# A change to a kernel

A Trainium2 kernel in Tile. Each change is traced through the code before it is run; then its result is given, and at the end why.

## The inputs

From the reference program:

~~~python
D_MODEL = 1024
BATCH = 1
SEQ = 512
DEPTH = 2
GRID_W = 64
CTX_LEN = 256
RET_HEADS = 4
RET_QK_DIM = 64
RET_V_DIM = 128
RET_CHUNK = 128
ATT_HEADS = 4
ATT_KV_HEADS = 2
ATT_HEAD_DIM = 128
ATT_BLOCK = 128
ROPE_THETA = 10000.0
POOL_WINDOWS = (2, 4, 8, 16)
POOL_GROUP_DIM = 128
N_BRANCH = 3
BRANCH_WIDTH = 512
FFN_DIM = 3584
N_EXPERTS = 8
TOP_K = 2
NORM_EPS = 1e-6
GN_EPS = 1e-5
RET_QK_WIDTH = RET_HEADS * RET_QK_DIM
RET_WIDTH = RET_HEADS * RET_V_DIM
ATT_Q_WIDTH = ATT_HEADS * ATT_HEAD_DIM
ATT_KV_WIDTH = ATT_KV_HEADS * ATT_HEAD_DIM
POOL_WIDTH = len(POOL_WINDOWS) * POOL_GROUP_DIM
IN_SPLITS = (RET_QK_WIDTH, RET_QK_WIDTH, RET_WIDTH, RET_WIDTH, ATT_Q_WIDTH, ATT_KV_WIDTH, ATT_KV_WIDTH, POOL_WIDTH, N_BRANCH * D_MODEL)
IN_WIDTH = sum(IN_SPLITS)
kernel_name = 'hybrid_retention_gqa_pool_moe_dit'
~~~

The reference program's inputs, by name, type and shape:

~~~text
x: float32 [1, 512, 1024]
c: float32 [1, 1024]
ctx: float32 [1, 256, 1024]
c_ctx: float32 [1024]
w_ada: float32 [2, 1024, 6144]
b_ada: float32 [2, 6144]
norm_mix: float32 [2, 1024]
norm_ffn: float32 [2, 1024]
w_in: float32 [2, 1024, 6144]
ret_decay: float32 [2, 2, 4]
ret_gn: float32 [2, 512]
attn_qn: float32 [2, 128]
attn_kn: float32 [2, 128]
pool_w: float32 [2, 4, 128, 128]
pool_scale: float32 [2, 512]
w_branch: float32 [2, 3, 512, 1024]
w_out: float32 [2, 1024, 1024]
ffn_w1: float32 [1, 1024, 3584]
ffn_w3: float32 [1, 1024, 3584]
ffn_w2: float32 [1, 3584, 1024]
moe_router: float32 [1, 1024, 8]
moe_router_b: float32 [1, 8]
moe_w1: float32 [1, 8, 1024, 3584]
moe_w3: float32 [1, 8, 1024, 3584]
moe_w2: float32 [1, 8, 3584, 1024]
final_norm: float32 [1024]
~~~

## The kernel

This version passes the check below. Parts that the changes do not touch are left out, as marked.

~~~python
import math
from contextlib import ExitStack
import numpy as np
import concourse.bass as bass
import concourse.tile as tile
from concourse import mybir
from concourse.bass import ds
from concourse._compat import with_exitstack
F32 = mybir.dt.float32
F32R = mybir.dt.float32r
BF = mybir.dt.bfloat16
I32 = mybir.dt.int32
U32 = mybir.dt.uint32
AF = mybir.ActivationFunctionType
OP = mybir.AluOpType
AX = mybir.AxisListType
PSUM = bass.MemoryType.PSUM
DRAM = bass.MemoryType.DRAM
D = 1024
L = 512
C = 256
T0 = L + C
KT = D // 128
F = 3584
FT = F // 128
NE = 8
EPS = 1e-6
# ... lines 28 to 31 left out
class Stream:
    def __init__(self, tc, raws, raw_bufs):
        self.nc, self.raws, self.raw_bufs = tc.nc, raws, raw_bufs
        self.items, self.halves, self.tiles = [], [], {}
# ... lines 36 to 38 left out
    def add(self, src, views):
# ... lines 40 to 58 left out
                t = self.raws[self.n_dma % len(self.raws)].tile([128, 2048], F32, name="raw")
# ... lines 60 to 72 left out
            hi = self.pool.tile([128, 1024], F32R, name="wh")
            lo = self.pool.tile([128, 1024], F32R, name="wl")
# ... lines 75 to 89 left out
def tile_backbone(
# ... lines 91 to 94 left out
    moe_w1, moe_w3, moe_w2, final_norm, tab, out, dbg=None,
):
    nc = tc.nc
    V, A, PE, G, SY = nc.vector, nc.scalar, nc.tensor, nc.gpsimd, nc.sync
    consts = ctx.enter_context(tc.tile_pool(name="consts", bufs=1, reuse_waits="tile"))
    rawp = ctx.enter_context(tc.tile_pool(name="rawp", bufs=2, reuse_waits="tile"))
    small = ctx.enter_context(tc.tile_pool(name="small", bufs=2, reuse_waits="tile"))
    vp = ctx.enter_context(tc.tile_pool(name="vecs", bufs=1, reuse_waits="tile"))
    dram = ctx.enter_context(tc.tile_pool(name="dram", bufs=1, space=DRAM, reuse_waits="tile"))
    def dump(name, ap):
        if dbg is not None and name in dbg:
# ... lines 106 to 113 left out
    def ada_sum(li, j, nv):
        acc = {}
        def use(h):
            def fn(raw):
                if h == 0:
                    acc["t"] = st["adap"].tile([128, 2, 512], F32, name="acc")
# ... lines 120 to 147 left out
    lcp = lc0.enter_context(tc.tile_pool(name="lcp", bufs=1, reuse_waits="tile"))
    diff = lcp.tile([128, 896], F32, name="diff")
    G.iota(diff, pattern=[[1, 896]], base=-384, channel_multiplier=-1, allow_small_or_imprecise_dtypes=True)
    V.tensor_scalar(ident, diff[:, 384:512], 0.0, None, op0=OP.is_equal)
    idp1 = lcp.tile([128, 128], F32, name="idp1")
    V.tensor_scalar(idp1, ident, 1.0, None, op0=OP.add)
# ... lines 154 to 158 left out
    def rsqrt(out_ap, v, n, make=None):
        def tl(nm, dt):
            return make() if make else small.tile([128, n], dt, name=f"rs_{nm}{n}")
        s = tl("s", I32).bitcast(I32)
        V.tensor_scalar(s, v.bitcast(I32), 1, None, op0=OP.logical_shift_right)
        s2 = s if make else tl("t", I32)
        V.tensor_scalar(s2, s, -1, magic, op0=OP.mult, op1=OP.add)
        vh = v if make else tl("v", F32)
        V.tensor_scalar(vh, v, -0.5, None, op0=OP.mult)
        r = s2.bitcast(F32)
        if make:
            a = make()
        for it in range(3):
            if not make:
                a = tl("a", F32)
            V.tensor_mul(a, r, r)
            V.tensor_mul(a, a, vh)
            r1 = out_ap if it == 2 else r if make else tl("r", F32)
            V.scalar_tensor_tensor(r1, a, 1.5, r, op0=OP.add, op1=OP.mult)
            r = r1
    def split(hi, lo, src):
        A.activation(hi, src, AF.Copy)
        V.tensor_sub(lo, src, hi)
# ... lines 182 to 207 left out
    g2b = vp.tile([128, D], F32, name="g2b")
# ... lines 209 to 230 left out
    def ada_sum_unit(li, j, nv):
        def fn(hs):
            acc = hs[1]
# ... lines 234 to 245 left out
    class Mixer:
# ... lines 247 to 361 left out
        def retention(self):
            li, T, mt = self.li, self.T, st["mt"]
            for pr in range(2):
# ... lines 365 to 382 left out
                for h in (2 * pr, 2 * pr + 1):
# ... lines 384 to 416 left out
                    prev = None
                    def scores(kts, q0, q1):
# ... lines 419 to 425 left out
                        for j, kt in enumerate(kts):
# ... lines 427 to 436 left out
                            got.append((sh, sl))
                        return got
                    def values(po, kts, s, n, first, last):
                        for j, kt in enumerate(kts):
                            sh, sl = s[j]
                            PE.matmul(po[:, :n], vh[:, kt], sh[:, :n], start=first and j == 0, stop=False)
                            PE.matmul(po[:, :n], vh[:, kt], sl[:, :n], start=False, stop=False)
                            PE.matmul(po[:, :n], vl[:, kt], sh[:, :n], start=False, stop=last and j == len(kts) - 1)
                    pairs = [(0, 1), (2, 3), (4, 5)]
                    for i, kts in enumerate(pairs):
                        if prev:
                            values(o, pairs[i - 1], prev, L, i == 1, False)
                        prev = scores(kts, 0, L)
                        yield
                    values(o, pairs[2], prev, L, False, True)
                    oT = mt([128, T], F32, "f3")
                    sq = mt([128, T], F32, "f3")
                    A.activation(oT[:, :L], o, AF.Copy)
                    A.activation(sq[:, :L], o, AF.Square)
                    if li == 0:
# ... lines 457 to 460 left out
                        A.activation(oT[:, L:], p[:, 0, :C], AF.Copy)
                        A.activation(sq[:, L:], p[:, 0, :C], AF.Square)
# ... lines 463 to 470 left out
                    V.scalar_tensor_tensor(y[:, :T], oT[:, :T], gnh[li][:, h:h + 1], self.raw.pop(f"rg{h}"), op0=OP.mult, op1=OP.mult)
                    G.dma_start(st["ysp", li][0][h], y[:, :T])
                    yield
            load_y(li, self, 0)
        def attention(self):
            li, T, mt = self.li, self.T, st["mt"]
            kT, vt = {}, {}
            for kv in range(2):
                yield from self.wait(f"sak{kv}", f"av{kv}")
                p = self.to_tokens(self.raw.pop(f"av{kv}"), 6)
                vh = mt([128, 6, 128], F32R, "avh")
                vl = mt([128, 6, 128], F32R, "avl")
                split(vh, vl, p)
# ... lines 484 to 486 left out
                t = self.raw.pop(f"ak{kv}")
# ... lines 488 to 490 left out
                self.rope(t, st["rope_a"], lambda s, x, hi=hi, lo=lo: split(hi[:, s], lo[:, s], x), True)
                kT[kv] = (hi, lo)
                yield
                for h in (2 * kv, 2 * kv + 1):
# ... lines 495 to 498 left out
                    self.rope(self.raw.pop(f"aq{h}"), st["rope_a"], lambda s, x: split(qh[:, s], ql[:, s], x), li == 0)
                    y = mt([128, T], F32, "yt")
                    yield
                    def probs(t):
# ... lines 503 to 506 left out
                        ts = slice(128 * t, 128 * t + 128)
                        for j in range(n // w):
                            ks = slice(k0 + j * w, k0 + j * w + w)
# ... lines 510 to 519 left out
                        A.activation(P[:, :n].rearrange("p (a b) -> p a b", b=w), pv, AF.Exp, bias=nb, scale=rs[:, t:t + 1], accum_out=sm)
# ... lines 521 to 524 left out
                    def turn(pn, ph, pl, j):
                        P, n = pn
                        p = self.to_tokens(P, n)
                        for i in range(n // 2):
                            split(ph[i][:, :, 128 * j:128 * j + 128], pl[i][:, :, 128 * j:128 * j + 128], p[:, 2 * i:2 * i + 2])
                    def weigh(ph, pl, t0):
                        kts = range(6) if t0 < 4 else range(4, 6)
                        p = st["s2"].tile([128, 2, 512], F32, name="s2")
                        for i, kt in enumerate(kts):
                            o = p[:, 0, :256]
                            PE.matmul(o, vt[kv][0][:, kt], ph[i // 2][:, i % 2], start=(i == 0), stop=False)
                            PE.matmul(o, vt[kv][0][:, kt], pl[i // 2][:, i % 2], start=False, stop=False)
                            PE.matmul(o, vt[kv][1][:, kt], ph[i // 2][:, i % 2], start=False, stop=(i == len(kts) - 1))
                        A.activation(y[:, 128 * t0:128 * t0 + 256], p[:, 0, :256], AF.Copy)
                    todo = [t for t in self.tiles]
                    prev, pend = None, None
                    for t in todo:
                        if pend:
                            weigh(*pend)
                            pend = None
                        if prev is not None:
                            if (t - 1) % 2 == 0:
                                pt = [[mt([128, 2, 256], F32R, n) for _ in range(3)] for n in ("pth", "ptl")]
                            turn(prev, *pt, (t - 1) % 2)
                            if (t - 1) % 2:
                                pend = (*pt, t - 2)
                        prev = probs(t)
                        yield
                    turn(prev, *pt, 1)
                    yield
                    weigh(*pt, todo[-1] - 1)
                    G.dma_start(st["ysp", li][1][h], y[:, :T])
                    yield
        def pooling(self):
            li, T, mt = self.li, self.T, st["mt"]
            for g, w in enumerate(WINS):
                yield from self.wait(f"u{g}")
                u = self.raw.pop(f"u{g}")
                if g == 0:
                    pw = mt([128, 4, 128], F32, "pw")
                    SY.dma_start(pw, pool_w[li].rearrange("g c d -> c g d"))
                    pwh = mt([128, 4, 128], F32R, "pwh")
                    pwl = mt([128, 4, 128], F32R, "pwl")
                    split(pwh, pwl, pw)
# ... lines 569 to 589 left out
                split(dh[:, :T], dl[:, :T], d[:, :T])
# ... lines 591 to 593 left out
                for j, (c0, c1) in enumerate(self.chunks):
# ... lines 595 to 598 left out
                    A.activation(y[:, c0:c1], o, AF.Copy, scale=vec[li][:, R_PS + g:R_PS + g + 1])
                G.dma_start(st["ysp", li][2][g], y[:, :T])
# ... lines 601 to 603 left out
    def load_y(li, m, b):
        st["yr"] = st["my"].tile([128, 4, m.T], F32, name="yr")
        G.dma_start(st["yr"], st["ysp", li][b].rearrange("h p t -> p h t"))
    def merge_units(li, m):
# ... lines 608 to 610 left out
        for b in range(3):
            for mq in range(2):
                ws.add(w_branch[li, b].rearrange("(k p) m -> p k m", p=128)[:, :, 512 * mq:512 * mq + 512], V_BR)
                for hf in range(2):
                    def fn(hs, b=b, mq=mq, hf=hf):
                        (wh, wl), = hs
                        mg = st["mg"]
                        if mq == 0 and hf == 0:
                            st["yh"] = [mg.tile([128, T], F32R, name="yh", bufs=5) for _ in range(4)]
                            st["yl"] = [mg.tile([128, T], F32R, name="yl", bufs=5) for _ in range(4)]
                            for k in range(4):
                                split(st["yh"][k], st["yl"][k], st["yr"][:, k])
# ... lines 623 to 625 left out
                        for q in range(2):
                            mt = 4 * mq + 2 * hf + q
                            gt = mg.tile([128, T], F32, name="gt", bufs=3)
                            SY.dma_start(gt, st["gsp", li][8 * b + mt])
                            for c0, c1 in chunks:
                                p = st["mm"].tile([128, 512], F32, name="mm")
                                pv = p[:, :c1 - c0]
                                for k in range(4):
                                    w0 = slice(128 * q, 128 * q + 128)
                                    PE.matmul(pv, wh[:, k, w0], yh[k][:, c0:c1], start=(k == 0), stop=False)
                                    PE.matmul(pv, wh[:, k, w0], yl[k][:, c0:c1], start=False, stop=False)
                                    PE.matmul(pv, wl[:, k, w0], yh[k][:, c0:c1], start=False, stop=(k == 3))
                                mixed = st["mixed"]
                                if b == 0:
                                    V.scalar_tensor_tensor(mixed[:, mt, c0:c1], gt[:, c0:c1], 1.0, pv, op0=OP.add, op1=OP.mult)
                                else:
                                    V.scalar_tensor_tensor(gt[:, c0:c1], gt[:, c0:c1], 1.0, pv, op0=OP.add, op1=OP.mult)
                                    (G if b == 1 else V).tensor_add(mixed[:, mt, c0:c1], mixed[:, mt, c0:c1], gt[:, c0:c1])
                            if b == 2:
                                A.activation(st["hh"][:, mt, :T], mixed[:, mt, :T], AF.Copy, scale=0.5)
                                V.scalar_tensor_tensor(st["hl"][:, mt, :T], mixed[:, mt, :T], 0.5, st["hh"][:, mt, :T], op0=OP.mult, op1=OP.subtract)
                    unit(ph, 1, fn)
    def out_units(li, m):
# ... lines 649 to 651 left out
        def part(mt, i):
            c0, c1, s = parts[i]
            wh, wl = kept[mt]
            p = st["mm"].tile([128, 512], F32, name="mm")
            pv = p[:, :c1 - c0]
            for k in range(KT):
                PE.matmul(pv, wh[:, k], st["hh"][:, k, c0:c1], start=(k == 0), stop=False)
                PE.matmul(pv, wh[:, k], st["hl"][:, k, c0:c1], start=False, stop=False)
                PE.matmul(pv, wl[:, k], st["hh"][:, k, c0:c1], start=False, stop=(k == KT - 1))
            xt = xv(mt, c0, c1)
            V.scalar_tensor_tensor(xt, pv, mod[li][:, s, 16 + mt:17 + mt], xt, op0=OP.mult, op1=OP.add)
# ... lines 663 to 678 left out
    def square_in(mt, c0, c1):
        if mt == 0:
            if c0 == 0:
                st["ssq"] = st["nrm"].tile([128, T0], F32, name="ssq")
            A.activation(st["ssq"][:, c0:c1], xv(0, c0, c1), AF.Square)
        else:
            q = st["nrm"].tile([128, L], F32, name="nt", bufs=3)[:, :c1 - c0]
            A.activation(q, xv(mt, c0, c1), AF.Square)
            V.tensor_add(st["ssq"][:, c0:c1], st["ssq"][:, c0:c1], q)
    def norm_part(s, wait=1, wait2=1):
# ... lines 689 to 692 left out
        later.extend([nothing] * wait + [lambda: got.append(norm_stat())] + [nothing] * wait2 + [lambda: norm_lat(got[0])])
    def norm_stat():
# ... lines 695 to 699 left out
        V.tensor_scalar(v, p[:, :n], 1.0 / D, EPS, op0=OP.mult, op1=OP.add)
        r = small.tile([128, n], F32, name=f"nr{n}")
        rsqrt(r, v, n)
        return r
    def norm_lat(r):
# ... lines 705 to 708 left out
        A.activation(rb, p, AF.Copy)
# ... lines 710 to 712 left out
    def norm_ctx():
# ... lines 714 to 716 left out
        V.tensor_scalar(v, p[:, :C], 1.0 / D, EPS, op0=OP.mult, op1=OP.add)
        r = st["ssq"][:, L:T0]
        rsqrt(r, v, C, wide)
        norm_scale(1, L, T0, r)
    def norm_scale(s, c0, c1, p):
        for k in range(KT):
            t = st["nrm"].tile([128, L], F32, name="nt", bufs=3)[:, :c1 - c0]
            hh, hl = st["hh"][:, k, c0:c1], st["hl"][:, k, c0:c1]
            E = G if s == 0 and k in (3, 6) else V
            E.tensor_mul(t, xv(k, c0, c1), p[:, :c1 - c0])
            sc, sh = AB[:, s, 0, k:k + 1], AB[:, s, 1, k:k + 1]
            A.activation(hh, t, AF.Identity, bias=sh, scale=sc)
            if k % 2 and E is V:
                V.tensor_scalar(t, t, sc, sh, op0=OP.mult, op1=OP.add)
            else:
                A.activation(t, t, AF.Identity, bias=sh, scale=sc)
            E.tensor_sub(hl, t, hh)
    GF = 4
    def ffn_units():
        def up(f, hs):
            (ah, al), (bh, bl) = hs
            fp = st["fp"]
            gh = fp.tile([128, T0], F32R, name="gh", bufs=GF + 2)
            gl = fp.tile([128, T0], F32R, name="gl", bufs=GF + 2)
            st["g", f] = (gh, gl)
            for c0, c1 in ((0, L), (L, T0)):
                ps = []
                for wh, wl in ((ah, al), (bh, bl)):
                    p = st["mm"].tile([128, 512], F32, name="mm")
                    pv = p[:, :c1 - c0]
                    for k in range(KT):
                        PE.matmul(pv, wh[:, k], st["hh"][:, k, c0:c1], start=(k == 0), stop=False)
                        PE.matmul(pv, wh[:, k], st["hl"][:, k, c0:c1], start=False, stop=False)
                        PE.matmul(pv, wl[:, k], st["hh"][:, k, c0:c1], start=False, stop=(k == KT - 1))
                    ps.append(pv)
# ... lines 752 to 756 left out
                split(gh[:, c0:c1], gl[:, c0:c1], sv)
        def down(g, hs):
            last = g == FT // GF - 1
            parts = [(0, 0, L), (1, L, T0)]
            jobs = [(mt, p) for p in parts for mt in range(KT)] if last else [(mt, p) for mt in range(KT) for p in parts]
            for mt, (s, c0, c1) in jobs:
                p = st["mm"].tile([128, 512], F32, name="mm")
                pv = p[:, :c1 - c0]
                for j in range(GF):
                    wh, wl = hs[j]
                    gh, gl = st["g", GF * g + j]
                    w0 = slice(128 * mt, 128 * mt + 128)
                    PE.matmul(pv, wh[:, 0, w0], gh[:, c0:c1], start=(j == 0), stop=False)
                    PE.matmul(pv, wh[:, 0, w0], gl[:, c0:c1], start=False, stop=False)
                    PE.matmul(pv, wl[:, 0, w0], gh[:, c0:c1], start=False, stop=(j == GF - 1))
                xt = xv(mt, c0, c1)
                V.scalar_tensor_tensor(xt, pv, mod[0][:, s, 40 + mt:41 + mt], xt, op0=OP.mult, op1=OP.add)
                if last:
# ... lines 775 to 780 left out
        def add_down(g):
            for j in range(GF // 2):
                r0 = (GF * g + 2 * j) * 128
                ws.add(ffn_w2[0, r0:r0 + 256].rearrange("(k p) m -> p k m", p=128), V_ROW)
# ... lines 785 to 797 left out
    order = ["u0 u2 rq0 rk0 rv0 rg0 g0 g2 g4 ada4 rv2 rg2 g6 ada5 g8 ada6 ak0 av0 aq0 g10 ada7 g12 ada8 g14 aq2 "
# ... lines 799 to 801 left out
    def plan_layer(li):
        m = mixers[li]
        for nm in order[li].split():
# ... lines 805 to 823 left out
    def add_w2(e, ch):
        for h in range(2):
            r0 = 512 * ch + 256 * h
            ws.add(moe_w2[0, e, r0:r0 + 256].rearrange("(k p) m -> p k m", p=128), V_ROW)
    todo = [(e, ch) for e in range(NE) for ch in range(NCH)]
    for i, (e, ch) in enumerate(todo):
        for w in (moe_w1, moe_w3):
            v = w[0, e].rearrange("(k p) m -> p k m", p=128)
            for h in range(2):
                ws.add(v[:, 4 * h:4 * h + 4, 512 * ch:512 * ch + 512], V_K4)
# ... lines 834 to 837 left out
    def run(ph, gen=None):
# ... lines 839 to 846 left out
        if gen is not None:
            for _ in gen:
                pass
    st["xsp"] = dram.tile([128, KT, T0], F32, name="xsp0")
    st["hS"] = dram.tile([L, D], F32, name="hS")
    st["acc"] = dram.tile([L + 128, D], F32, name="acc")
    st["lg"] = vp.tile([128, 4, NE], F32, name="lg")
    for li in range(2):
        T = T0 if li == 0 else L
        st["gsp", li] = [dram.tile([128, T], F32, name=f"gsp{li}_{j}") for j in range(24)]
        st["ysp", li] = [dram.tile([4, 128, T], F32, name=f"ysp{li}_{b}") for b in range(3)]
# ... lines 858 to 863 left out
    hpool = hp0.enter_context(tc.tile_pool(name="hpool", bufs=1, reuse_waits="tile"))
# ... lines 865 to 867 left out
    wpool = wp0.enter_context(tc.tile_pool(name="wpool", bufs=4, reuse_waits="tile"))
    st["wpool"] = wpool
    st["adap"] = wp0.enter_context(tc.tile_pool(name="adap", bufs=2, reuse_waits="tile"))
    ws.stage(wpool, 3, limits["mix0"])
    with tc.tile_pool(name="start", bufs=1, reuse_waits="tile") as sp, tc.tile_pool(name="start_ps", bufs=8, space=PSUM, reuse_waits="tile") as mm:
        st["mm"], st["sp"] = mm, sp
        st["accr"] = lambda t: (lambda r: [r[:, :512], r[:, 512:]])(sp.tile([128, D], F32, name="junk"))
        xtok = sp.tile([128, 6, D], F32, name="xtok")
# ... lines 876 to 879 left out
        def load_x(t):
            SY.dma_start(xtok[:, t], x[0, 128 * t:128 * t + 128] if t < 4 else ctxt[0, 128 * t - L:128 * t - L + 128])
        def load_ada(j, h):
            r = rawp.tile([128, 2048], F32, name="raw") if (j, h) == (3, 0) else sp.tile([128, 2048], F32, name="araw", bufs=3)
            SY.dma_start(r.rearrange("p (k m) -> p k m", k=4), ada_src(0, j, h))
# ... lines 885 to 894 left out
        A.dma_start(rdb, bass.AP(tensor=ret_decay.tensor, offset=ret_decay.offset, ap=[[0, 128], [1, 16]]))
# ... lines 896 to 898 left out
        A.activation(th, p[:, :16], AF.Tanh, scale=0.5)
        V.scalar_tensor_tensor(scol, th, 1.0, p[:, :16], op0=OP.add, op1=OP.mult)
        V.tensor_scalar(scol, scol, 0.5, None, op0=OP.mult)
        ss = sp.tile([128, 6], F32, name="ss")
        xT = sp.tile([128, KT, T0], F32, name="xT0")
        def turn(t):
            junk = sp.tile([128, D], F32, name="junk")
            A.activation(junk, xtok[:, t], AF.Square, accum_out=ss[:, t:t + 1])
            for h in range(2):
# ... lines 908 to 914 left out
                else:
                    A.activation(dst, pv, AF.Copy)
# ... lines 917 to 928 left out
        V.tensor_scalar(vv, ss, 1.0 / D, EPS, op0=OP.mult, op1=OP.add)
        rr = sp.tile([128, 6], F32, name="rr")
        rsqrt(rr, vv, 6)
# ... lines 932 to 936 left out
        def spread_rr():
            for t0, t1 in ((0, 4), (4, 6)):
# ... lines 939 to 941 left out
                rb.append(p[:, :128 * (t1 - t0)])
# ... lines 943 to 949 left out
        SY.dma_start(st["xsp"], xT)
        SY.dma_start(rope_t, tab[:, :2048].rearrange("p (a b) -> p a b", a=4))
        A.dma_start(ptab, tab[:, 2048:2112].rearrange("p (a b c) -> p a b c", a=4, b=2))
        A.dma_start(g2b, bass.AP(tensor=b_ada.tensor, offset=b_ada[1, 5 * D:6 * D].offset, ap=[[0, 128], [1, D]]))
        A.activation(lg2, rdb, AF.Exp)
        V.tensor_scalar(lgc, lg2, -1.0, None, op0=OP.mult)
        def norm0(k):
            for s, (c0, c1) in enumerate(((0, L), (L, T0))):
                sc, sh = AB[:, s, 0, k:k + 1], AB[:, s, 1, k:k + 1]
                A.activation(st["hh"][:, k, c0:c1], u[:, k, c0:c1], AF.Identity, bias=sh, scale=sc)
                if k % 4 == 3:
                    A.activation(u[:, k, c0:c1], u[:, k, c0:c1], AF.Identity, bias=sh, scale=sc)
                else:
                    V.tensor_scalar(u[:, k, c0:c1], u[:, k, c0:c1], sc, sh, op0=OP.mult, op1=OP.add)
# ... lines 964 to 970 left out
    def router_setup():
# ... lines 972 to 975 left out
        A.dma_start(rbt, bass.AP(tensor=moe_router_b.tensor, offset=moe_router_b.offset, ap=[[0, 128], [1, NE]]))
        modulation(1, 1, R_NFFN)
        st["abrow"] = []
        for w in range(2):
# ... lines 980 to 982 left out
            r = nrm.tile([128, D], F32, name=f"abrow{w}")
            A.activation(r.rearrange("p (a b) -> p a b", a=2), p, AF.Copy)
            st["abrow"].append(r)
# ... lines 986 to 993 left out
        G.iota(jp, pattern=[[1, 128]], base=0, channel_multiplier=-1, allow_small_or_imprecise_dtypes=True)
        V.tensor_scalar(upper, jp, 0.0, None, op0=OP.is_gt)
        V.memset(onesb, 1.0)
        G.iota(e8, pattern=[[1, NE]], base=0, channel_multiplier=0, allow_small_or_imprecise_dtypes=True)
        G.iota(slot, pattern=[[1, SL]], base=1, channel_multiplier=0, allow_small_or_imprecise_dtypes=True)
        G.iota(tp[:, 0:1], pattern=[[1, 1]], base=0, channel_multiplier=1, allow_small_or_imprecise_dtypes=True)
        V.tensor_scalar(tp[:, 1:2], tp[:, 0:1], float(L), None, op0=OP.add)
# ... lines 1001 to 1005 left out
        zero = nrm.tile([128, D], F32, name="rowx", bufs=2)
        V.memset(zero, 0.0)
        A.dma_start(st["acc"][L:], zero)
    CAP, OVF = 128, 64
    SL = CAP + OVF
# ... lines 1011 to 1013 left out
    slot = vp.tile([128, SL], F32, name="slot")
# ... lines 1015 to 1018 left out
    def router_half(i):
# ... lines 1020 to 1025 left out
        for j in range(2):
# ... lines 1027 to 1030 left out
            junk = nrm.tile([128, D], F32, name="rowh", bufs=2)
            A.activation(junk.rearrange("p (a b) -> p a b", a=2), p, AF.Square, accum_out=ss[:, j:j + 1])
            for k in range(KT):
                PE.matmul(lp[:, NE * t:NE * t + NE], xv(k, 128 * t, 128 * t + 128), st["rw"][:, k], start=(k == 0), stop=(k == KT - 1))
            ps.append(p)
        v = small.tile([128, 2], F32, name="rvar")
        V.tensor_scalar(v, ss, 1.0 / D, EPS, op0=OP.mult, op1=OP.add)
        r = small.tile([128, 2], F32, name="rrs")
        rsqrt(r, v, 2)
        hs = [nrm.tile([128, D], F32, name="rowh", bufs=2) for _ in range(2)]
        for j in range(2):
            V.tensor_mul(hs[j], ps[j].rearrange("p a b -> p (a b)"), st["abrow"][0])
        for j in range(2):
            t = 2 * i + j
            V.scalar_tensor_tensor(lg[:, t], lp[:, NE * t:NE * t + NE], r[:, j:j + 1], st["rb"], op0=OP.mult, op1=OP.add)
            V.max(top[:, t], lg[:, t])
            V.max_index(idx[:, t], top[:, t], lg[:, t])
        for j in range(2):
            t = 2 * i + j
            V.scalar_tensor_tensor(hs[j], hs[j], r[:, j:j + 1], st["abrow"][1], op0=OP.mult, op1=OP.add)
            SY.dma_start(st["hS"][128 * t:128 * t + 128], hs[j])
            x_ = nrm.tile([128, D], F32, name="rowx", bufs=2)
            A.activation(x_.rearrange("p (a b) -> p a b", a=2), ps[j], AF.Copy)
            SY.dma_start(st["acc"][128 * t:128 * t + 128], x_)
    def moe():
        es = ExitStack()
        mo = es.enter_context(tc.tile_pool(name="mo", bufs=1, reuse_waits="tile"))
        ew = ExitStack()
        rawp2 = ew.enter_context(tc.tile_pool(name="rawp2", bufs=4, reuse_waits="tile"))
        wm = ew.enter_context(tc.tile_pool(name="wm", bufs=13, reuse_waits="tile"))
        pa = es.enter_context(tc.tile_pool(name="pa", bufs=1, space=PSUM, reuse_waits="tile"))
        ws.raws, ws.raw_bufs = [rawp2, rawp2, rawp, rawp, rawp2, rawp2], 6
        ws.stage(wm, 5, limits["moe"])
        ws.on_pool = range(ws.n_split, ws.n_split + 6, 2)
        def bank(tag):
            return pa.tile([128, 512], F32, name=tag)
        def banks(tag):
            return pa.tile([128, 2, 512], F32, name=tag)
        hS, acc, lg = st["hS"], st["acc"], st["lg"]
# ... lines 1070 to 1072 left out
        for j in range(2):
            V.tensor_tensor(sel[:, j], idf[:, :, j:j + 1].to_broadcast([128, 4, NE]), e8[:, None, :].to_broadcast([128, 4, NE]), op=OP.is_equal)
        selb = mo.tile([128, 4, NE], BF, name="selb")
        V.tensor_add(selb, sel[:, 0], sel[:, 1])
        rp = bank("tr")
# ... lines 1078 to 1085 left out
        V.scalar_tensor_tensor(pos, rp[:, :4 * NE].rearrange("p (t e) -> p t e", e=NE), 1.0, selb, op0=OP.add, op1=OP.mult)
# ... lines 1087 to 1094 left out
        def weights():
            wt = mo.tile([128, 4, 2], F32, name="wt")
            ex = mo.tile([128, 4], F32, name="ex")
            V.tensor_sub(ex, top[:, :, 1], top[:, :, 0])
            A.activation(ex, ex, AF.Exp)
            V.tensor_scalar(wt[:, :, 0], ex, 1.0, None, op0=OP.add)
            V.reciprocal(wt[:, :, 0], wt[:, :, 0])
            V.tensor_mul(wt[:, :, 1], ex, wt[:, :, 0])
# ... lines 1103 to 1112 left out
        mx = ew.enter_context(tc.tile_pool(name="moex", bufs=1, side="right", reuse_waits="tile"))
        def slots_a(posv, slotv, n):
            oh = mx.tile([128, 4, SL], BF, name="oh")
            for t in range(4):
                V.tensor_scalar(oh[:, t, :n], slotv[:, :n], posv(t), None, op0=OP.is_equal)
            return oh
        def slots_b(oh, n, rows, wv=None):
            p = bank("tr")
# ... lines 1121 to 1129 left out
            for i, (s0, s1) in enumerate(parts):
                m = s1 - s0
                c = mx.tile([128, 8], F32, name=f"slc{i}", bufs=2)
                w = 2 if wv is None else 6
                V.tensor_copy(c[:m, :w], p[:m, 6 * i:6 * i + w])
                got.append(c)
            for i, (s0, s1) in enumerate(parts):
                m = s1 - s0
                ii = mx.tile([128, 2], I32, name=f"sli{i}", bufs=2)
                V.tensor_copy(ii[:m, 0:1], got[i][:m, 0:1])
                res.append((m, ii))
            rows.extend(gather(res))
            for (m, ii), c in zip(res, got):
                V.tensor_scalar(c[:m, 6:7], c[:m, 1:2], -1.0, 1.0, op0=OP.mult, op1=OP.add)
                V.scalar_tensor_tensor(ii[:m, 1:2], tp[:m, 1:2], c[:m, 6:7], c[:m, 0:1], op0=OP.mult, op1=OP.add)
# ... lines 1145 to 1149 left out
        def take_weights(cs, c, parts):
            got = []
            for i, (s0, s1) in enumerate(parts):
                m = s1 - s0
                w = mx.tile([128, 2], F32, name=f"slw{i}", bufs=2)
                V.tensor_add(w[:m, 0:1], cs[i][:m, c:c + 1], cs[i][:m, c + 1:c + 2])
                V.tensor_add(w[:m, 1:2], w[:m, 0:1], cs[i][:m, c + 2:c + 3])
                got.append(w[:, 1:2])
            return got
        def gather(res):
            out_ = []
            for i, (m, ii) in enumerate(res):
                g = mx.tile([128, D], F32, name=f"gat{i}", tag=("gat", "yo")[i], bufs=1)
                G.indirect_dma_start(out=g[:m], out_offset=None, in_=hS,
                                     in_offset=bass.IndirectOffsetOnAxis(ap=ii[:m, 0:1], axis=0))
                out_.append(g)
            return out_
        def turn_rows(g, m, hi, lo, qs=None):
            w = 4 if m == 128 else 8
            for q in range(KT // w) if qs is None else qs:
                p = bank("tr")
                pv = p[:, :w * m].rearrange("p (k m) -> p k m", k=w)
                for k in range(w):
                    kk = w * q + k
                    PE.transpose(pv[:, k], g[:m, 128 * kk:128 * kk + 128], ident[:m, :m])
                split(hi[:, w * q:w * q + w], lo[:, w * q:w * q + w], pv)
        def scatter(y, m, ii):
            G.indirect_dma_start(out=acc, out_offset=bass.IndirectOffsetOnAxis(ap=ii[:m, 1:2], axis=0),
                                 in_=y[:m], in_offset=None, compute_op=OP.add)
        def up3(p, W, xh, xl):
            for k in range(KT):
                wh, wl = W[k // 2][0][:, k % 2], W[k // 2][1][:, k % 2]
                PE.matmul(p, xh[:, k], wh, start=(k == 0), stop=False)
                PE.matmul(p, xl[:, k], wh, start=False, stop=False)
                PE.matmul(p, xh[:, k], wl, start=False, stop=(k == KT - 1))
        def turn_g(g, n, hi, lo):
            p = bank("tr")
            pv = p[:, :4 * n].rearrange("p (k m) -> p k m", k=4)
# ... lines 1188 to 1201 stand in the diff
            def prep(self, i):
                e = self.e
                if i == 0:
                    self.oh = slots_a(lambda t: pos[:, t, e:e + 1], slot, SL)
                elif i == 1:
                    self.rows = []
                    if e:
                        self.slots, self.w = slots_b(self.oh, SL, self.rows, lambda t: wts[:, t, e])
                    else:
                        self.slots = slots_b(self.oh, SL, self.rows)
                elif i == 2:
                    self.xh = mx.tile([128, KT, 128], F32R, name="xh", bufs=2)
                    self.xl = mx.tile([128, KT, 128], F32R, name="xl", bufs=2)
                    turn_rows(self.rows[0], 128, self.xh, self.xl, [0])
                elif i == 3:
                    turn_rows(self.rows[0], 128, self.xh, self.xl, [1])
                else:
                    if e == 0:
                        p, parts = bank("tr"), [(0, 128), (128, SL)]
                        weigh_slots(p, 0, 4, self.oh, lambda t: wts[:, t, e], parts)
                        cs = [mx.tile([128, 8], F32, name=f"slc{i}", bufs=2) for i in range(2)]
                        for i, (s0, s1) in enumerate(parts):
                            V.tensor_copy(cs[i][:s1 - s0, :4], p[:s1 - s0, 4 * i:4 * i + 4])
                        self.w = take_weights(cs, 0, parts)
                    self.xo = mx.tile([128, KT, 128], F32R, name="xo", bufs=1)
                    turn_rows(self.rows[1], OVF, self.xo[:, :, :OVF], self.xo[:, :, OVF:])
        experts = [Expert(e) for e in range(NE)]
        halved = {}
        def fold(p, n):
            t = mx.tile([OVF, 512], F32, name="fold", bufs=1)
            A.activation(t[:, :n], p[OVF:, :n], AF.Copy)
            V.tensor_add(t[:, :n], t[:, :n], p[:OVF, :n])
            return t
        def up2(W, xo, tag):
            p = bank(tag)
            n = 0
            for k in range(KT):
                for w in W[k // 2]:
                    PE.matmul(p, xo[:, k], w[:, k % 2], start=(n == 0), stop=(n == 2 * KT - 1))
                    n += 1
            return p
        def down2(y2, W, go, first, last):
            for j in range(4):
                for n in range(2):
# ... lines 1246 to 1253 stand in the diff
            weigh(yo, ex.y.rearrange("p a b -> p (a b)"), f)
            scatter(yo, 128, ii)
        def finish2(ex):
            (m, ii), f = ex.slots[1], ex.w[1]
            yo = mx.tile([OVF, D], F32, name="yo", tag="yo", bufs=1)
            for n in range(2):
                t = fold(ex.y2[:, n], 512)
                s = slice(512 * n, 512 * n + 512)
                V.scalar_tensor_tensor(yo[:, s], t, f[:m], g2b[:m, s], op0=OP.mult, op1=OP.mult)
            scatter(yo, m, ii)
        for i in range(5):
            experts[0].prep(i)
            if i == 1:
                weights()
                ws.pump()
            if i == 4:
                ws.ahead = 13
                ws.pump()
                ws.ahead = 5
        def turn_ovf(g2):
            go = mx.tile([128, 4, 128], F32R, name="go", tag="go", bufs=1)
            turn_g(g2, OVF, go[:, :, :OVF], go[:, :, OVF:])
            return go
        prev = None
        es.enter_context(tc.manual_schedule())
        def down_ovf(W2, go):
            ex, ch = prev[:2]
            if ch == 0:
                ex.y2 = banks("y2")
            down2(ex.y2, W2, go, ch == 0, ch == NCH - 1)
            if ch == NCH - 1:
                finish2(ex)
        def down_prev(W2, gh, gl):
            ex, ch = prev[:2]
            if ch == 0:
                ex.y = banks("y")
            down3(ex.y, W2, gh, gl, ch == 0, ch == NCH - 1)
            if ch == NCH - 1:
                finish(ex)
        def turn_prev():
            gh = mx.tile([128, 4, 128], F32R, name="gth", bufs=1)
            gl = mx.tile([128, 4, 128], F32R, name="gtl", bufs=1)
            turn_g(prev[2], 128, gh, gl)
            return gh, gl
        def last_ovf(W2):
            with tc.If(prev[4] > CAP):
                down_ovf(W2, prev[3])
        for e in range(NE):
            ex = experts[e]
            nxt = experts[e + 1] if e + 1 < NE else None
            count = nc.values_load(cnti[0:1, e:e + 1], min_val=0, max_val=L)
            for ch in range(NCH):
# ... lines 1306 to 1309 left out
                a = bank("a")
                up3(a, W1, ex.xh, ex.xl)
                if prev:
                    gp = turn_prev()
                g = mx.tile([128, 512], F32, name="g", bufs=1)
# ... lines 1315 to 1317 left out
                b = bank("b")
                up3(b, W3, ex.xh, ex.xl)
                V.tensor_mul(g, g, b)
                if nxt and ch in (2, 4, 5):
                    nxt.prep({2: 1, 4: 2, 5: 3}[ch])
                g2 = mx.tile([OVF, 512], F32, name="g2", bufs=2)
                if prev:
                    W2 = ws.take(4)
                if ch == 0 and prev:
                    last_ovf(W2)
                with tc.If(count > CAP):
                    t = fold(up2(W1, ex.xo, "z"), 512)
                    A.activation(g2, t, AF.Silu)
                    if ch:
                        go = turn_ovf(prev[3])
                    t = fold(up2(W3, ex.xo, "a"), 512)
                    V.tensor_mul(g2, g2, t)
                    if ch:
                        down_ovf(W2, go)
                    if ch == NCH - 1:
                        g2 = turn_ovf(g2)
                if nxt is None and ch == NCH - 1:
                    ws.ahead = 2
                ws.pump()
                if prev:
                    down_prev(W2, *gp)
                ws.pump()
                prev = (ex, ch, g, g2, count)
                if nxt and ch == NCH - 1:
                    nxt.prep(4)
# ... lines 1348 to 1354 stand in the diff
                ce = nc.values_load(cnti[0:1, ds(ei, 1)], min_val=0, max_val=L)
                pe_t = mx.tile([128, 4], F32, name="pe_t")
                V.tensor_copy(pe_t, pos[:, :, ds(ei, 1)].rearrange("p t o -> p (t o)"))
                au_t = mx.tile([128, 4, 4], BF, name="au_t")
                V.tensor_copy(au_t, wts[:, :, ds(ei, 1), :].rearrange("p t o c -> p t (o c)"))
                for base in range(SL, L, 128):
                    with tc.If(ce > base):
                        sl2 = mx.tile([128, 128], F32, name="sl2")
                        V.tensor_scalar(sl2, slot[:, :128], float(base), None, op0=OP.add)
                        oh = slots_a(lambda t: pe_t[:, t:t + 1], sl2, 128)
                        rows = []
                        res, sw = slots_b(oh, 128, rows, lambda t: au_t[:, t])
# ... lines 1367 to 1373 stand in the diff
                                W = []
                                for h in range(4):
                                    r = rawp.tile([128, 2048], F32, name="raw")
                                    src = w[0, ds(ei, 1), 256 * h:256 * h + 256, 512 * ch:512 * ch + 512]
                                    SY.dma_start(r[:, :1024].rearrange("p (k m) -> p k m", k=2),
                                                 src.rearrange("o (k p) m -> p (o k) m", p=128))
                                    wh = wm.tile([128, 1024], F32R, name="wh")
                                    wl = wm.tile([128, 1024], F32R, name="wl")
                                    split(wh, wl, r[:, :1024])
                                    W.append((wh.rearrange("p (k m) -> p k m", k=2), wl.rearrange("p (k m) -> p k m", k=2)))
                                p = bank(tag)
                                up3(p, W, xh, xl)
                                ps.append(p)
                            g = mx.tile([128, 512], F32, name="g", bufs=1)
                            A.activation(g, ps[0], AF.Silu)
                            V.tensor_mul(g, g, ps[1])
                            gh = mx.tile([128, 4, 128], F32R, name="gth", bufs=1)
                            gl = mx.tile([128, 4, 128], F32R, name="gtl", bufs=1)
                            turn_g(g, 128, gh, gl)
                            W = []
                            for j in range(4):
                                r = rawp.tile([128, 2048], F32, name="raw")
                                src = moe_w2[0, ds(ei, 1), 512 * ch + 128 * j:512 * ch + 128 * j + 128]
                                SY.dma_start(r[:, :1024], src.rearrange("o p m -> p (o m)"))
                                wh = wm.tile([128, 1024], F32R, name="wh")
                                wl = wm.tile([128, 1024], F32R, name="wl")
                                split(wh, wl, r[:, :1024])
                                W.append((wh.rearrange("p (k m) -> p k m", k=1), wl.rearrange("p (k m) -> p k m", k=1)))
                            down3(y, W, gh, gl, ch == 0, ch == NCH - 1)
                        (m, ii), f = res[0], sw[0]
# ... lines 1404 to 1430 stand in the diff
        T = m.T
        with tc.tile_pool(name="mix_mm", bufs=3, space=PSUM, reuse_waits="tile") as mm, tc.tile_pool(name="mix_s2", bufs=2, space=PSUM) as s2, \
                tc.tile_pool(name="mix_po", bufs=1, space=PSUM, reuse_waits="tile") as po:
            st["mm"], st["s2"], st["po"] = mm, s2, po
            n3, n2 = (15, 8) if li == 0 else (8, 14)
            my = ExitStack()
            st["my"] = my.enter_context(tc.tile_pool(name="my", bufs=1, side="right", reuse_waits="tile"))
            with tc.tile_pool(name="mx", bufs=1, side="right", reuse_waits="tile") as mx:
                def mt(shape, dt, name):
                    by = 4 * int(np.prod(shape[1:]))
                    if by <= 64:
                        return small.tile(shape, dt, name=name, bufs=2)
                    if by <= 2048:
                        return mx.tile(shape, dt, name=name, tag="t2", bufs=n2)
                    n = by // 4
                    t = mx.tile([128, n], dt, name=name, tag="t3", bufs=n3, padded_shape=[128, 896])
                    return t if len(shape) == 2 else t.rearrange("p (a b) -> p a b", a=shape[1])
                st["mt"] = mt
                st["accr"] = lambda t: [t[:, 1]] if t is not None else [mt([128, 512], F32, "accr") for _ in range(2)]
                ws.stage(st["wpool"], 3, limits[f"mix{li}"])
                def seq():
                    yield from m.pooling()
                    yield from m.retention()
                    yield from m.attention()
                run(f"mix{li}", seq())
            with tc.tile_pool(name="mg", bufs=1, side="right", reuse_waits="tile") as mg:
                st["mg"] = mg
                st["mixed"] = mg.tile([128, KT, T], F32, name="mixed")
                ws.stage(st["wpool"], 3 + li, limits[f"merge{li}"] + 3 + li)
                run(f"merge{li}")
                for b in range(3):
                    dump(f"y{b}_{li}", st["ysp", li][b])
            my.close()
            if li == 0:
                st["xrc"] = xc = ExitStack()
                st["xc"] = xc.enter_context(tc.tile_pool(name="xc", bufs=1, side="right", reuse_waits="tile")).tile([128, KT, C], F32, name="xc")
                SY.dma_start(st["xc"], st["xsp"][:, :, L:])
                st["nrm"] = xc.enter_context(tc.tile_pool(name="nrm0", bufs=1, side="right", reuse_waits="tile"))
# ... lines 1469 to 1472 left out
            st["xl"] = xr.enter_context(tc.tile_pool(name=f"xl{li}", bufs=1, side="right", reuse_waits="tile")).tile([128, KT, L], F32, name="xl")
            SY.dma_start(st["xl"], st["xsp"][:, :, :L])
            if li:
                st["nrm"] = xr.enter_context(tc.tile_pool(name="nrm1", bufs=1, side="right", reuse_waits="tile"))
            with tc.tile_pool(name="wo", bufs=5 - li, side="right", reuse_waits="tile") as wo:
# ... lines 1478 to 1485 left out
    def open_left(*pools):
        es = ExitStack()
        return es, [es.enter_context(tc.tile_pool(name=n, bufs=b, reuse_waits="tile")) for n, b in pools]
# ... lines 1489 to 1493 left out
    st["accr"] = lambda t: [t[:, 1]] if t is not None else (lambda r: [r[:, 0], r[:, 1]])(st["adap"].tile([128, 2, 512], F32, name="acc"))
    with tc.tile_pool(name="ffn_mm", bufs=8, space=PSUM, reuse_waits="tile") as mm:
        st["mm"] = mm
        ws.stage(st["wpool"], 3, limits["mix1"])
        with tc.tile_pool(name="fp", bufs=1, side="right", reuse_waits="tile") as fp:
# ... lines 1499 to 1507 left out
        G.dma_start(st["xsp"], xv(slice(0, KT), 0, L))
# ... lines 1509 to 1519 left out
INS = ['x', 'c', 'ctx', 'c_ctx', 'w_ada', 'b_ada', 'norm_mix', 'norm_ffn', 'w_in', 'ret_decay', 'ret_gn', 'attn_qn',
       'attn_kn', 'pool_w', 'pool_scale', 'w_branch', 'w_out', 'ffn_w1', 'ffn_w3', 'ffn_w2', 'moe_router',
       'moe_router_b', 'moe_w1', 'moe_w3', 'moe_w2', 'final_norm']
# ... lines 1523 to 1544 left out
def kernel(**inputs):
# ... lines 1546 to 1549 left out
    for name in INS + ["tab"]:
        a = tables() if name == "tab" else np.ascontiguousarray(inputs[name])
        arrays[f"in_{name}_dram"] = a
        args.append(nc.dram_tensor(f"in_{name}_dram", a.shape, mybir.dt.from_np(a.dtype), kind="ExternalInput").ap())
    args.append(nc.dram_tensor("out_0_dram", (1, L, D), F32, kind="ExternalOutput").ap())
# ... lines 1555 to 1558 left out
~~~

## The check

Each version is built for the chip and then run in the instruction-level simulator with its race detector on. The run must end, and the outputs must be finite and agree with the reference within bounds. A version can fail by a data race, a semaphore race, a deadlock, NaN or inf, wrong values, a read of memory that it has not written, or a refusal by the build. The simulator fills memory that was never written with NaN and refuses most reads of bytes that still belong to an earlier tile. Tile gives a tile its slot at its first write; tiles of one tag take their slots in the order in which the code first writes them, while other ready work may be reordered; a deadlock over slots is found when the kernel is built.

## Change 1, to the kernel above

~~~diff
--- before.py
+++ after.py
@@ -1188,14 +1188,13 @@
             for j in range(4):
                 PE.transpose(pv[:, j], g[:n, 128 * j:128 * j + 128], ident[:n, :n])
             split(hi, lo, pv)
-        def down3(y, W, gh, gl, first, last):
-            for j in range(4):
+        def down3(y, W, gh, gl, first, last, order=None):
+            for j, n in order or [(j, n) for j in range(4) for n in range(2)]:
                 wh, wl = W[j]
-                for n in range(2):
-                    s = slice(512 * n, 512 * n + 512)
-                    PE.matmul(y[:, n], gh[:, j], wh[:, 0, s], start=first and j == 0, stop=False)
-                    PE.matmul(y[:, n], gl[:, j], wh[:, 0, s], start=False, stop=False)
-                    PE.matmul(y[:, n], gh[:, j], wl[:, 0, s], start=False, stop=last and j == 3)
+                s = slice(512 * n, 512 * n + 512)
+                PE.matmul(y[:, n], gh[:, j], wh[:, 0, s], start=first and j == 0, stop=False)
+                PE.matmul(y[:, n], gl[:, j], wh[:, 0, s], start=False, stop=False)
+                PE.matmul(y[:, n], gh[:, j], wl[:, 0, s], start=False, stop=last and j == 3)
         class Expert:
             def __init__(self, e):
                 self.e = e
@@ -1246,8 +1245,8 @@
                     for i, w in enumerate(W[j]):
                         PE.matmul(y2[:, n], go[:, j], w[:, 0, 512 * n:512 * n + 512], start=first and j == 0 and i == 0,
                                   stop=last and j == 3 and i == 1)
-        def weigh(yo, y, f):
-            V.scalar_tensor_tensor(yo, y, f, g2b, op0=OP.mult, op1=OP.mult)
+        def weigh(yo, y, f, s=slice(0, D)):
+            V.scalar_tensor_tensor(yo, y, f, g2b[:, s], op0=OP.mult, op1=OP.mult)
         def finish(ex):
             (m, ii), f = ex.slots[0], ex.w[0]
             yo = mx.tile([128, D], F32, name="yo", tag="yo", bufs=1)
@@ -1348,7 +1347,8 @@
         gp = turn_prev()
         W2 = ws.take(4)
         last_ovf(W2)
-        down_prev(W2, *gp)
+        ex = prev[0]
+        down3(ex.y, W2, *gp, False, True, [(j, n) for n in range(2) for j in range(4)])
         most = nc.values_load(cnti[0:1, NE:NE + 1], min_val=0, max_val=L)
         with tc.If(most > SL):
             with tc.For_i(0, NE, 1) as ei:
@@ -1367,7 +1367,7 @@
                         xh = mx.tile([128, KT, 128], F32R, name="xh", bufs=2)
                         xl = mx.tile([128, KT, 128], F32R, name="xl", bufs=2)
                         turn_rows(rows[0], 128, xh, xl)
-                        y = banks("y")
+                        y = banks("y2")
                         for ch in range(NCH):
                             ps = []
                             for w, tag in ((moe_w1, "a"), (moe_w3, "b")):
@@ -1404,27 +1404,50 @@
                         yo = mx.tile([128, D], F32, name="yo", tag="yo", bufs=1)
                         weigh(yo, y.rearrange("p a b -> p (a b)"), f)
                         scatter(yo, 128, ii)
+        xs = []
+        for i in range(2):
+            xp = rawp2.tile([128, 2048], F32, name="raw")
+            for t in range(2):
+                xs.append(xp[:, D * t:D * t + D])
+                SY.dma_start(xs[-1], acc[256 * i + 128 * t:256 * i + 128 * t + 128])
+        fj = rawp2.tile([128, 2048], F32, name="raw")
+        fnb, junk = fj[:, :D], fj[:, D:]
+        A.dma_start(fnb, bass.AP(tensor=final_norm.tensor, offset=final_norm.offset, ap=[[0, 128], [1, D]]))
+        yhl = rawp2.tile([128, 2048], F32R, name="raw")
+        (m, ii), f = ex.slots[0], ex.w[0]
+        tf = mx.tile([128, 8], F32, name="slc0", bufs=2)
+        V.tensor_copy(tf[:, 4:5], ii[:, 0:1])
+        to = mx.tile([128, KT, 128], F32R, name="xo", bufs=1)
+        for t in range(4):
+            V.tensor_scalar(tf[:, t:t + 1], tf[:, 4:5], float(1 - 128 * t), None, op0=OP.add)
+            V.tensor_scalar(to[:, t], slot[:, :128], tf[:, t:t + 1], None, op0=OP.is_equal)
+        yo = mx.tile([128, D], F32, name="yo", tag="yo", bufs=1)
+        for n in range(2):
+            s = slice(512 * n, 512 * n + 512)
+            weigh(yo[:, s], ex.y[:, n], f, s)
+            split(yhl[:, s], yhl[:, D + 512 * n:D + 512 * n + 512], yo[:, s])
+        y2, y = banks("y2"), banks("y")
+        os = [[y2[:, 0], y2[:, 1]], [bank("a"), bank("b")], [bank("z"), bank("tr")], [y[:, 0], y[:, 1]]]
+        ssf = mx.tile([128, 16], F32, name="ssf", bufs=1)
+        for n in range(2):
+            s = slice(512 * n, 512 * n + 512)
+            for t in range(4):
+                PE.matmul(os[t][n], to[:, t], yhl[:, s], start=True, stop=False)
+                PE.matmul(os[t][n], to[:, t], yhl[:, D + 512 * n:D + 512 * n + 512], start=False, stop=True)
+            for t in range(4):
+                V.tensor_add(xs[t][:, s], xs[t][:, s], os[t][n])
+                A.activation(junk[:, s], xs[t][:, s], AF.Square, accum_out=ssf[:, 4 * n + t:4 * n + t + 1])
+        V.tensor_mul(xs[0], xs[0], fnb)
+        V.tensor_add(ssf[:, 8:12], ssf[:, 0:4], ssf[:, 4:8])
+        V.tensor_scalar(ssf[:, 8:12], ssf[:, 8:12], 1.0 / D, EPS, op0=OP.mult, op1=OP.add)
+        rf = ssf[:, 12:16]
+        rsqrt(rf, ssf[:, 8:12], 4)
+        A.activation(xs[0], xs[0], AF.Copy, scale=rf[:, 0:1])
+        for t in range(1, 4):
+            V.scalar_tensor_tensor(xs[t], xs[t], rf[:, t:t + 1], fnb, op0=OP.mult, op1=OP.mult)
+        for t in (1, 0, 2, 3):
+            SY.dma_start(out[0, 128 * t:128 * t + 128], xs[t])
         ew.close()
-        fin = es.enter_context(tc.tile_pool(name="fin", bufs=1, side="right", reuse_waits="tile"))
-        fnb = fin.tile([128, D], F32, name="fnb")
-        A.dma_start(fnb, bass.AP(tensor=final_norm.tensor, offset=final_norm.offset, ap=[[0, 128], [1, D]]))
-        ssf = fin.tile([128, 4], F32, name="ssf")
-        vf = fin.tile([128, 4], F32, name="vf")
-        rf = fin.tile([128, 4], F32, name="rf")
-        xs = [fin.tile([128, D], F32, name="xt", bufs=4) for _ in range(4)]
-        for t in range(4):
-            SY.dma_start(xs[t], acc[128 * t:128 * t + 128])
-        xf = [fin.tile([128, D], F32, name="xf", bufs=4) for _ in range(4)]
-        for h in (slice(0, 2), slice(2, 4)):
-            for t in range(h.start, h.stop):
-                junk = fin.tile([128, D], F32, name="fj", bufs=2)
-                A.activation(junk, xs[t], AF.Square, accum_out=ssf[:, t:t + 1])
-                (G if t else V).tensor_mul(xf[t], xs[t], fnb)
-            V.tensor_scalar(vf[:, h], ssf[:, h], 1.0 / D, EPS, op0=OP.mult, op1=OP.add)
-            rsqrt(rf[:, h], vf[:, h], 2)
-            for t in range(h.start, h.stop):
-                V.tensor_scalar(xf[t], xf[t], rf[:, t:t + 1], None, op0=OP.mult)
-                SY.dma_start(out[0, 128 * t:128 * t + 128], xf[t])
         es.close()
     def mix_phase(li):
         m = mixers[li]
~~~

### Trace

1. The hunks, in order.
- `down3` gains `order=None`. It touches `y` (two banks) and the operands `gh`, `gl`, `W`.
- `weigh` gains `s` and reads `g2b[:, s]`.
- The last `down_prev(W2, *gp)` becomes `ex = prev[0]` plus a direct `down3(ex.y, ...)`, so `finish` of expert 7 is gone.
- The overflow loop takes `banks("y2")` instead of `banks("y")`.
- The tail is rewritten. It uses four `rawp2` "raw" tiles, tags "slc0", "xo", "yo" and "ssf" of `mx`, all eight PSUM banks, and `rsqrt` with n=4. Pool `fin` is removed, and `ew.close()` moves below the tail.

2. `down3` by default. The list gives (0,0),(0,1),(1,0),...,(3,1), the same sequence as the old nested loops. In the last call `*gp` supplies `gh, gl`, then first=False, last=True, order=(0,0),(1,0),(2,0),(3,0),(0,1),...,(3,1). With 7 chunks (3584/512), chunk 0 of expert 7 is sent down at ch=1 with first=True, which creates `ex.y`. The last call only accumulates. Bank n gets no second `start`, and each n occupies its own 2 KiB bank, so no `has_written` bits of the other group are cleared. This closes.

3. `weigh`. `finish` calls it with s=slice(0, 1024), so `g2b[:, 0:1024]` is the old operand. In the tail the call is `weigh(yo[:, s], ex.y[:, n], f, s)`: [128,512] from PSUM, a [128,1] scalar, and [128,512] from SBUF. Only one tensor input is in PSUM, which the Trainium skill (PSUM page) requires of VectorE. Shapes agree.

4. PSUM slots. Pool `pa` has bufs=1 and tags tr, a, b, z (one bank each) and y, y2 (two each), eight in all. Does the overflow loop overwrite `ex.y`, now live through it? It uses "a", "b", "tr" and "y2" only. Its `y2` follows `finish2` of expert 7 in `last_ovf`, whose `fold(ex.y2[:, n], 512)` is the last reader of the old tile. No conflict, and no tile waits on `ex.y`.

5. SBUF tiles that now live across the loop: `ex.slots[0]` ("sli0", bufs=2) and `ex.w[0]` ("slw0", bufs=2). Before, both ended in `finish(ex)`, ahead of the loop. Now one slot of each tag stays held. The loop body has bases 192, 320 and 448, each taking one sli0 and one slw0. Base 192 can have expert 6's old slot. Does base 320 need expert 7's slot? The allocator draws from a free pool, and base 192's tile ends at its `scatter(yo, 128, ii)`, before base 320 writes its own. One free slot per tag is therefore enough, in turn. Only a strict rotation would wait on expert 7's tile and deadlock; the described free pool does not. This remains the chief doubt.

6. Other live values. `gp` and `W2` are consumed before the loop. `ex` is not rebound in the printed loop lines. `(m, ii), f` is rebound inside the loop but set again by `(m, ii), f = ex.slots[0], ex.w[0]`.

7. Raw slots. `rawp2` has bufs=4. The tail takes `xp` twice, `fj` and `yhl`: exactly four, each [128,2048] of 4-byte elements. Earlier users are stream loads, whose splits precede the tail; the overflow loop uses `rawp`, not `rawp2`. The stream body is left out, but the printed lines leave no raw tile live. No fifth tile is requested, so there is no cycle.

8. `xs` loads. i=0: rows 0 and 128; i=1: rows 256 and 384. Each is 128 rows into a half tile. Do they see all scatters? The scatters of experts 0 to 6, `finish2` of expert 7 and the overflow scatters precede the loads in the code, and `acc` is a DRAM tile whose accesses Tile orders. Expert 7's main rows are absent from `acc` and must come from the matmuls.

9. The one-hot. `tf[:, 4:5]` is `ii[:, 0:1]`, the token index used by `gather`. For t=0 the scalar is tok+1, for t=3 tok−383. `slot` begins at 1, so column q matches when q = tok − 128t. With tok=400, t=3: scalar 17, column 16, row 384+16=400. Correct.

10. Empty slots. Column 0 of `ii` was not given the `tp[:, 1:2]` dump offset; that is only in column 1. For an empty slot the one-hot is all zero, so column 0 is 0 and it matches token 0. Does token 0 get false additions? `f` there is the sum of weight columns computed through the same one-hot by `take_weights`, hence 0, and `ex.y` is the finite FFN of gathered row 0. So `yo` is 0 and adds 0. This closes. All 128 rows of `ii` and `f` are written, since part 0 has m=128.

11. Tag "xo". `to` has [128,8,128] F32R; four of eight blocks are written and only `to[:, t]`, t<4, is read. Expert 7's `xo` ends with `up2` in its last chunk. Tag "slc0" was last held by temporaries already turned into `ii` and `w`. Tag "yo" was held by scattered rows already read by their DMA. Nothing live is replaced.

12. `split` into `yhl`. n=0: high 0:512, low 1024:1536. n=1: high 512:1024, low 1536:2048. The matmuls read `yhl[:, s]` and `yhl[:, D + 512n : ...]`, the same ranges. `to` entries of 0 and 1 make high plus low reproduce `yo` by the same split that the weights use. Both operands are F32R, stationary [128,128], moving [128,512].

13. The new `banks("y")`. Its first write is `os[3][0]` at n=0, t=3. The slot must be free of `ex.y`; the two `weigh` calls both stand in the preceding loop, so the last read of `ex.y` is ahead of that write, and neither depends on the later matmuls. No cycle, even under `manual_schedule`. The other outputs are y2[0], y2[1], a, b, z, tr. Each of the eight has its own bank, start=True then one accumulate. The adds for n=0 read y2[:,0], a, z, y[:,0] while n=1 writes y2[:,1], b, tr, y[:,1]: different banks, hence no collision.

14. Sums. Column 4n+t gets the square sum of half n of tile t; columns 0:4 plus 4:8 go to 8:12. All eight columns are written before that add. `junk` is the second half of `fj`, `fnb` the first; they do not overlap. `V.tensor_mul(xs[0], xs[0], fnb)` follows the squares of xs[0], and Tile orders the write after the ScalarE reads.

15. `rsqrt(rf, ssf[:, 8:12], 4)`. `make` is None, so it takes [128,4] tiles from `small` and writes `ssf[:, 12:16]`; input and output are disjoint. Row 0 becomes x·fnb·r on ScalarE, rows 1 to 3 x·r·fnb on VectorE. All operands start at partition 0. Stores cover t=1,0,2,3, so every output row is written once. Growth is at most five small tags and 64 bytes, and `fin` goes away; the total cannot be formed.

16. Closing. `ew.close()` still precedes `es.close()`, and the tail's `mx` and `rawp2` tiles are used before it.

17. Weighing. No fault follows from the printed lines. The riskiest new access is `V.tensor_copy(tf[:, 4:5], ii[:, 0:1])`, on a tile kept across the overflow loop and with token 0 for empty slots. The zero `f` in `weigh` closes the value side, and the free slot left in "sli0" and "slw0" closes the slot side. What remains is the allocator's treatment of that loop, and unseen space. The forecast is a pass.

Verdict before the run: it passes the check (chance of passing: 79 in 100).

### Result

The version deadlocked.

~~~text
DeadlockException: Deadlock detected!
Tile sli0_31325 (needed by I-31271, BassTileConditionalBlock from kernel.py::1353) is waiting for a slot of tag 'sli0' (without tag= or offset=, a tile's tag is its name) of pool 'moex' (bufs=2); only 1 of that tag's slots is held (by sli0_28653), but this control-flow block can't start until as many are free as its body uses.
If the tiles on a line above must be live at the same time, raise bufs= for their tag or give some of them another tag.
  line 1578, in kernel: with tile.TileContext(nc) as tc:
~~~

## Trying a fix

The message says that the block of line 1353, `with tc.If(most > SL):`, waits for 'sli0' in pool 'moex' (bufs=2): `sli0_28653` holds one slot, and the block starts only when as many are free as its body uses. The body writes "sli0" for bases 192, 320 and 448, so it likely asks for both slots. The change dropped expert 7's `finish` and reads `ex.slots[0]` after the block, so that slot cannot be freed before the block. `ex.w[0]` holds "slw0" (bufs=2) in the same way. Step 5's reuse in turn does not satisfy a block's entry demand. A repair has to end both reads before the block. Copies in `ssf`, a tag that the body lacks, do so without more space; raising `bufs=` could raise the body's demand as well.

~~~diff
--- before.py
+++ after.py
@@ -1350,4 +1350,7 @@
         ex = prev[0]
         down3(ex.y, W2, *gp, False, True, [(j, n) for n in range(2) for j in range(4)])
+        ssf = mx.tile([128, 16], F32, name="ssf", bufs=1)
+        V.tensor_copy(ssf[:, 8:9], ex.slots[0][1][:, 0:1])
+        V.tensor_copy(ssf[:, 9:10], ex.w[0])
         most = nc.values_load(cnti[0:1, NE:NE + 1], min_val=0, max_val=L)
         with tc.If(most > SL):
@@ -1415,10 +1418,9 @@
         A.dma_start(fnb, bass.AP(tensor=final_norm.tensor, offset=final_norm.offset, ap=[[0, 128], [1, D]]))
         yhl = rawp2.tile([128, 2048], F32R, name="raw")
-        (m, ii), f = ex.slots[0], ex.w[0]
+        f = ssf[:, 9:10]
         tf = mx.tile([128, 8], F32, name="slc0", bufs=2)
-        V.tensor_copy(tf[:, 4:5], ii[:, 0:1])
         to = mx.tile([128, KT, 128], F32R, name="xo", bufs=1)
         for t in range(4):
-            V.tensor_scalar(tf[:, t:t + 1], tf[:, 4:5], float(1 - 128 * t), None, op0=OP.add)
+            V.tensor_scalar(tf[:, t:t + 1], ssf[:, 8:9], float(1 - 128 * t), None, op0=OP.add)
             V.tensor_scalar(to[:, t], slot[:, :128], tf[:, t:t + 1], None, op0=OP.is_equal)
         yo = mx.tile([128, D], F32, name="yo", tag="yo", bufs=1)
@@ -1429,5 +1431,4 @@
         y2, y = banks("y2"), banks("y")
         os = [[y2[:, 0], y2[:, 1]], [bank("a"), bank("b")], [bank("z"), bank("tr")], [y[:, 0], y[:, 1]]]
-        ssf = mx.tile([128, 16], F32, name="ssf", bufs=1)
         for n in range(2):
             s = slice(512 * n, 512 * n + 512)
~~~

Both small tiles now end at copies that stand before the block, so both slots of "sli0" and "slw0" can be free at its start. `ssf` keeps its shape and tag and adds no bytes. Columns 8 and 9 are last read by the one-hot and by `weigh`, before the sums overwrite 8:12. A left-out line of the body or a fault of the tail that the deadlock hid remains the risk; a pass is the likelier outcome. Chance of passing: 82 in 100.

The patched version passed the check.

The run confirms that, once both reads stand before the block, the build orders it and the outputs pass; the patched version was not run on a chip. It does not test the "slw0" copy alone, and the message names only "sli0". The text before the patch went too far in saying that a repair "has to end both reads before the block": the message also offers more `bufs=` or another tag, and neither was tried. The patch cures the fault and keeps the rewritten tail. `ssf` is now held across the block; its sums in 8:12 must follow the reads of columns 8 and 9.

## Why change 1 failed

The rule comes from the message: a Tile control-flow block starts only when, for a tag of which its own tiles hold no slot yet, as many slots are free as the whole body uses, at most `bufs`, however its own tiles could take turns. Before the change, `down_prev(W2, *gp)` ended in `finish(ex)` ahead of the block, so the last reads of `ex.slots[0]` and `ex.w[0]` lay before it, with the same three `slots_b` calls in the body.

On a chip. The build stops while the instructions are being ordered, so no program exists and nothing reaches a chip.

The trace in hindsight. Step 5 reached the right tiles and closed them wrongly: "One free slot per tag is therefore enough, in turn." It supposed that only a strict rotation could fail, and did not ask what the block needs free before it starts. Three `slots_b` calls against `bufs=2`, with one slot read only after the block, gave reason to doubt it before the run.

Step 4 asked the equivalent question for PSUM and found that `banks("y2")` frees the block from `ex.y`. Step 17 repeated the claim as "the free slot left in "sli0" and "slw0" closes the slot side", though it rightly named the allocator's treatment of the loop as what remained. Its sentence "No fault follows from the printed lines" rested on that claim and was false too. For `ii` and `f`, step 6 checked only that the names were set again, not how long the tiles live.

To carry over. When a change moves a tile's last read from before a Tile control-flow block, an `If` or a loop, to after it, count the slots of that tile's tag that the whole body uses, at most `bufs`. If that read stays behind the block, as it does here under `manual_schedule`, and those slots and the held tile, where the body does not itself use it, exceed `bufs`, the block cannot start, even where the body's own tiles could take turns.
